# A change to a kernel

A Trainium2 kernel in raw Bass. Each change is traced through the code before it is run; then its result is given, and at the end why.

## The inputs

From the reference program:

~~~python
D_MODEL = 1024
BATCH = 1
SEQ = 256
DEPTH = 2
GRID_W = 64
CTX_LEN = 256
N_MIXERS = 2
EPS = 1e-6
N_MOD = 6
M_HEADS = 8
M_DK = 64
M_DV = 128
M_CHUNK = 64
M_CONV = 3
M_F_BIAS = 3.5
H_HEADS = 8
H_DK = 128
H_DV = 128
H_CHUNK = 32
FFN_HIDDEN = 2816
N_EXPERTS = 8
TOP_K = 2
EXPERT_HIDDEN = 2816
F32 = jnp.float32
kernel_name = 'hybrid_mlstm_hgrn2_moe_dit'
_drawn_inputs = setup_inputs
def setup_inputs(seed: int = 0) -> dict:
    key = jax.random.key(seed)
    keys = jax.random.split(key, 24)
    D = D_MODEL
    n_even = (DEPTH + 1) // 2
    n_odd = DEPTH // 2
    m_in = 2 * M_HEADS * M_DK + 2 * M_HEADS * M_DV + 4 * M_HEADS
    h_in = 3 * H_HEADS * H_DK + 2 * H_HEADS * H_DV
    def nrm(k, shape, scale):
        return jax.random.normal(k, shape, jnp.float32) * scale
    gate_offset = jnp.tile(jnp.array([0.0, M_F_BIAS, 0.0, M_F_BIAS], jnp.float32)[:, None], (1, M_HEADS))
    return {
        'x': nrm(keys[0], (BATCH, SEQ, D), 1.0),
        'c': nrm(keys[1], (BATCH, D), 1.0),
        'ctx': nrm(keys[2], (BATCH, CTX_LEN, D), 1.0),
        'c_ctx': nrm(keys[3], (D,), 1.0),
        'mod_w': nrm(keys[4], (DEPTH, D, N_MOD * D), 0.5 * D ** -0.5),
        'mod_b': nrm(keys[5], (DEPTH, N_MOD * D), 0.02),
        'norm_g': 1.0 + nrm(keys[6], (DEPTH, 4, D), 0.1),
        'm_w_in': nrm(keys[7], (n_even, D, m_in), D ** -0.5),
        'm_b_gate': gate_offset + nrm(keys[8], (n_even, 4, M_HEADS), 0.5),
        'm_w_conv': nrm(keys[9], (n_even, M_CONV, 2 * M_HEADS * M_DK), M_CONV ** -0.5),
        'm_g_head': 1.0 + nrm(keys[10], (n_even, M_HEADS * M_DV), 0.1),
        'm_w_out': nrm(keys[11], (n_even, M_HEADS * M_DV, D), (M_HEADS * M_DV) ** -0.5),
        'h_w_in': nrm(keys[12], (n_odd, D, h_in), D ** -0.5),
        'h_b_f': nrm(keys[13], (n_odd, 2, H_HEADS * H_DK), 0.1),
        'h_lb_raw': nrm(keys[14], (n_odd, 2, H_HEADS * H_DK), 1.0),
        'h_g_head': 1.0 + nrm(keys[15], (n_odd, H_HEADS * H_DV), 0.1),
        'h_w_out': nrm(keys[16], (n_odd, H_HEADS * H_DV, D), (H_HEADS * H_DV) ** -0.5),
        'f_w_gu': nrm(keys[17], (n_even, D, 2 * FFN_HIDDEN), D ** -0.5),
        'f_w_down': nrm(keys[18], (n_even, FFN_HIDDEN, D), FFN_HIDDEN ** -0.5),
        'e_w_router': nrm(keys[19], (n_odd, D, N_EXPERTS), D ** -0.5),
        'e_b_router': nrm(keys[20], (n_odd, N_EXPERTS), 0.01),
        'e_w_gu': nrm(keys[21], (n_odd, N_EXPERTS, D, 2 * EXPERT_HIDDEN), D ** -0.5),
        'e_w_down': nrm(keys[22], (n_odd, N_EXPERTS, EXPERT_HIDDEN, D), EXPERT_HIDDEN ** -0.5),
    }
def setup_inputs(seed=0):
    import zlib
    import numpy as np
    out = dict(_drawn_inputs(seed))
    spreads = {}
    factors = {'h_b_f': 2.876, 'e_b_router': 8.0}
    for name, (base, spread) in spreads.items():
        noise = np.random.default_rng([zlib.crc32(name.encode()), seed]).standard_normal(out[name].shape)
        drawn = base * np.exp(spread * noise) if base else spread * noise
        out[name] = jnp.asarray(drawn.astype(out[name].dtype))
    for name, factor in factors.items():
        out[name] = (out[name] * factor).astype(out[name].dtype)
    return out
~~~

## The kernel

This version passes the check below. Parts that the changes do not touch are left out, as marked.

~~~python
from contextlib import ExitStack
import concourse.bass as bass
from concourse import mybir
from concourse.alu_op_type import AluOpType as ALU
F32 = mybir.dt.float32
F32R = mybir.dt.float32r
I32 = mybir.dt.int32
U8 = mybir.dt.uint8
ACT = mybir.ActivationFunctionType
AX = mybir.AxisListType
P = 128
D = 1024
KD = D // P
# ... lines 14 to 16 left out
HALF = 512
# ... lines 18 to 26 left out
FC = FFN // P
F_GROUP = 8
# ... lines 29 to 54 left out
        self.engine, self.sem, self.n = engine, sem, 0
# ... lines 56 to 124 left out
class Background:
# ... lines 126 to 128 left out
    def __init__(self, k, sem):
# ... lines 130 to 133 left out
        self.first_op, self.first_step, self.gains_before = [0], [0], [0]
        for q in range(len(self.MODS)):
            n = len(self.streams(q))
            self.first_op.append(self.first_op[-1] + KD * n)
            self.first_step.append(self.first_step[-1] + (2 * n if self.is_gate(q) else 1))
            self.gains_before.append(self.gains_before[-1] + (n if self.is_gate(q) else 0))
        self.acc, self.bias_rows = {}, {}
# ... lines 141 to 167 left out
    def op(self, dve, i, n):
# ... lines 169 to 173 left out
        if c == 0:
            if n == 0:
                dve.wait_ge(self.bias_in, 16 * (q + 1))
                if q in self.ACC_BEFORE:
                    dve.wait_ge(self.summed, self.first_step[self.ACC_BEFORE[q] + 1])
        else:
            dve.wait_ge(self.used, self.ops_through(i - 1) - len(streams) + n + 1)
        self.nc.vector.scalar_tensor_tensor(out=self.acc[q][j], in0=self.slot(i), scalar=self.k.c_cols[:, c, j:j + 1],
                                            in1=self.bias_rows[q] if c == 0 else self.acc[q][j],
# ... lines 183 to 186 left out
    def sum(self, pe, q, n, bank, taken):
        k, streams = self.k, self.streams(q)
        pe.wait_ge(self.used, self.first_op[q + 1])
        if taken:
            pe.wait_ge(self.taken, taken)
        if self.is_gate(q):
            j, half = streams[n // 2], n % 2
            last = self.nc.tensor.matmul(k.ps[:, bank, :], k.ones[:, :], self.acc[q][j][:, half * HALF:(half + 1) * HALF],
                                         start=True, stop=True)
        else:
            for j in streams:
                for c in range(KD):
                    last = self.nc.tensor.matmul(k.ps[:, bank, 2 * c + j:2 * c + j + 1], self.acc[q][j][:, c * P:(c + 1) * P],
                                                 k.ones[:, 0:1], start=True, stop=True)
        last.then_inc(self.summed, 1)
    def take(self, dve, q, n, bank):
        k, streams = self.k, self.streams(q)
        layer, m = self.MODS[q]
        dve.wait_ge(self.summed, self.first_step[q] + n + 1)
        if self.is_gate(q):
            dve.wait_ge(self.gain_in, 16 * self.gains_before[q + 1])
            j, half = streams[n // 2], n % 2
            gate = k.gate[:, m // 3, j, half * HALF:(half + 1) * HALF]
            self.nc.vector.tensor_tensor(gate, gate, k.ps[:, bank, :], ALU.mult).then_inc(self.taken, 1)
        else:
            j0, j1 = streams[0], streams[-1] + 1
            self.nc.vector.tensor_copy(k.mod_cols[:, m, :, j0:j1],
                                       k.ps[:, bank, 0:2 * KD].rearrange("p (c j) -> p c j", j=2)[:, :, j0:j1]).then_inc(self.taken, 1)
    def scale(self, dve, q):
        layer, m = self.MODS[q]
        dve.wait_ge(self.taken, self.first_step[q + 1])
        return mod_scale(self.k, layer, m // 3)
class SideVector:
    def __init__(self, k, m):
# ... lines 221 to 223 left out
        self.added, self.summed, self.taken = k.sem("side_added"), k.sem("side_summed"), k.sem("side_taken")
# ... lines 225 to 227 left out
    def acc(self, j):
        return self.sums[:, j * D:(j + 1) * D]
    def load_bias(self, sp):
        sp.wait_ge(self.cleared, 1)
        for j in range(2):
            sp.dma_start(self.acc(j)[0:1, :], self.k.a["mod_b"][0:1, self.m * D:(self.m + 1) * D]).then_inc(self.bias_in, 16)
# ... lines 234 to 237 left out
    def multiply(self, act, n):
# ... lines 239 to 241 left out
        if n:
            act.wait_ge(self.added, n)
        self.nc.scalar.activation(self.product, self.slots[c % 2], ACT.Copy, scale=self.k.c_cols[:, c, j:j + 1]).then_inc(self.scaled, 1)
    def add_all(self, pool):
        pool.memset(self.sums, 0.0).then_inc(self.cleared, 1)
        pool.wait_ge(self.bias_in, 32)
        for n in range(2 * KD):
            if n >= 2:
                pool.wait_ge(self.added, n - 1)
            pool.wait_ge(self.scaled, n + 1)
            acc = self.acc(n % 2)
            pool.tensor_tensor(acc, acc, self.product, ALU.add).then_inc(self.added, 1)
    def sum(self, pe, bank):
        pe.wait_ge(self.added, 2 * KD)
        for j in range(2):
            for c in range(KD):
                last = self.nc.tensor.matmul(self.k.ps[:, bank, 2 * c + j:2 * c + j + 1], self.acc(j)[:, c * P:(c + 1) * P],
                                             self.k.ones[:, 0:1], start=True, stop=True)
        last.then_inc(self.summed, 1)
    def take(self, dve, bank):
        dve.wait_ge(self.summed, 1)
        self.nc.vector.tensor_copy(self.k.mod_cols[:, self.m, :, :],
                                   self.k.ps[:, bank, 0:2 * KD].rearrange("p (c j) -> p c j", j=2)).then_inc(self.taken, 1)
def mod_scale(k, layer, which):
    gain = k.vcol[:, (layer * 4 + 2 * which) * KD:(layer * 4 + 2 * which + 1) * KD]
# ... lines 267 to 273 stand in the diff
    c_in, rows_in, small_in = k.sem("c_in"), k.sem("rows_in"), k.sem("small_in")
    made, same_made, iota_made = k.sem("ones_made"), k.sem("same_made"), k.sem("iota_made")
    silu_done, lb_done, turned, c_turned = k.sem("silu_done"), k.sem("lb_done"), k.sem("rows_turned"), k.sem("c_turned")
    own, lb_ready, c_ready, cols_kept = k.sem("setup_chain"), k.sem("lb_ready"), k.sem("c_ready"), k.sem("cols_kept")
    first_in = [k.sem(f"first_in{n}") for n in range(FIRST)]
    row_ready, row_copied, cols_ready, scaled = (k.sem("first_" + n) for n in ("row_ready", "row_copied", "cols_ready", "scaled"))
    cols_added, vector_added = k.sem("first_cols_added"), k.sem("first_vector_added")
    vector_acc = k.junk.rearrange("p (j n) -> p j n", j=2)
# ... lines 282 to 284 left out
    rows = k.ex[0:2, 2 * D:3 * D].rearrange("p (b n) -> p b n", b=2)
    staged = [x.rearrange("p (c n) -> p c n", c=KD) for x in k.first_units]
    with nc.Block() as block:
        @block.sync
        def _(sp):
            def unit(n):
                for h in range(2):
                    source = a["mod_w"][0, h * HALF:(h + 1) * HALF, n * HALF:(n + 1) * HALF].rearrange("(k p) n -> p k n", p=P)
                    sp.dma_start(staged[n][:, 4 * h:4 * h + 4, :], source).then_inc(first_in[n], 16)
            sp.dma_start(k.crows[0:8, :], a["c_ctx"].rearrange("(k p) -> k p", p=P)).then_inc(c_in, 16)
            sp.dma_start(k.crows[8:16, :], a["c"][0].rearrange("(k p) -> k p", p=P)).then_inc(c_in, 16)
            unit(0)
            unit(1)
            unit(2)
            sp.dma_start(k.resid[:, 0:2, :], a["ctx"][0].rearrange("(t p) d -> p t d", p=P)).then_inc(k.x_in, 16)
            sp.dma_start(k.resid[:, 2:4, :], a["x"][0].rearrange("(t p) d -> p t d", p=P)).then_inc(k.x_in, 16)
            unit(3)
# ... lines 302 to 304 left out
        def _(pool):
            pool.memset(k.ones[:, :], 1.0).then_inc(made, 1)
            pool.wait_ge(made, 1)
            pool.affine_select(out=k.ident[:, :], in_=k.ones[:, :], compare_op=ALU.is_equal, fill=0.0, base=0,
                               pattern=[[-1, P]], channel_multiplier=1).then_inc(made, 1)
            pool.affine_select(out=k.before[:, :], in_=k.ones[:, :], compare_op=ALU.is_gt, fill=0.0, base=0,
                               pattern=[[1, P]], channel_multiplier=-1).then_inc(made, 1)
            pool.affine_select(out=k.after[:, :], in_=k.ones[:, :], compare_op=ALU.is_gt, fill=0.0, base=0,
# ... lines 313 to 315 left out
            for i in range(8):
                size, n = 2 ** i, P // 2 ** i
                view = same[:, i, :].rearrange("p (b l) -> p b l", l=size)
                pool.affine_select(out=view, in_=k.ones[:, :].rearrange("p (b l) -> p b l", l=size),
# ... lines 320 to 326 left out
        def _(act):
# ... lines 328 to 343 left out
            def copy_row(n):
                act.wait_ge(row_ready, n + 1)
                if n >= 2:
                    act.wait_ge(cols_ready, 1)
                nc.scalar.activation(rows[0:2, n % 2, :], k.ps[0:2, 2 + n % 2, :], ACT.Copy).then_inc(row_copied, 1)
# ... lines 349 to 356 left out
            for n in range(1, len(BY_ROW)):
                copy_row(n)
            act.wait_ge(scaled, 1)
            for n, c in enumerate(BANK_ORDER):
# ... lines 361 to 366 left out
        def _(pe):
            pe.wait_ge(made, 2)
            pe.wait_ge(silu_done, 1)
            nc.tensor.transpose(k.ps[:, 1, 0:16], k.crows[0:16, :], k.ident[0:16, 0:16]).then_inc(c_turned, 1)
            pe.wait_ge(rows_in, 112)
            nc.tensor.transpose(k.ps[:, 0, 0:120], k.vrows[0:120, :], k.ident[0:120, 0:120])
            nc.tensor.transpose(k.ps[:, 0, 128:144], k.brows[0:16, :], k.ident[0:16, 0:16])
            nc.tensor.transpose(k.ps[:, 0, 256:288], k.crows[0:32, :], k.ident[0:32, 0:32]).then_inc(turned, 1)
            def turn_row(n):
                pe.wait_ge(row_copied, n + 1)
                for c in range(4):
                    at = (4 * BY_ROW[n] + c) * 2
# ... lines 379 to 401 stand in the diff
            def turn_tokens(c):
                for i in range(NT):
                    last = nc.tensor.transpose(k.ps[:, c, i * P:(i + 1) * P], k.tok[:, i, c * P:(c + 1) * P], k.ident[:, :])
                last.then_inc(tok_turned, 1)
            pe.wait_ge(normed, NT)
# ... lines 407 to 414 stand in the diff
        @block.vector
        def _(dve):
            chain = Chain(dve, own)
            dve.wait_ge(c_turned, 1)
            nc.vector.tensor_copy(k.c_cols[:, :, :], k.ps[:, 1, 0:16].rearrange("p (j k) -> p k j", j=2)).then_inc(c_ready, 1)
# ... lines 420 to 429 left out
            for g, (src, dst) in enumerate(((0, 0), (16, 8), (8, 0), (24, 8))):
                nc.vector.tensor_copy(k.gate_sel[0:32, g, dst:dst + 8], k.ident[0:32, src:src + 8])
# ... lines 432 to 442 left out
            dve.wait_ge(first_in[BY_VECTOR], 32)
            for c in range(KD):
                for j in range(2):
                    weights, scalar, acc = staged[BY_VECTOR][:, c, :], k.c_cols[:, c, j:j + 1], vector_acc[:, j, :]
                    if c == 0:
                        dve.wait_ge(c_ready, 1)
                        nc.vector.tensor_scalar(acc, weights, scalar, None, ALU.mult).then_inc(vector_added, 1)
                    else:
                        dve.wait_ge(vector_added, 2 * (c - 1) + j + 1)
                        nc.vector.scalar_tensor_tensor(out=acc, in0=weights, scalar=scalar, in1=acc, op0=ALU.mult,
                                                       op1=ALU.add).then_inc(vector_added, 1)
            dve.wait_ge(root, 1)
            nc.vector.reciprocal(k.rstd[:, 0:NT], k.rms[:, 0:NT]).then_inc(recip, 1)
# ... lines 456 to 461 stand in the diff
                                    k.bias_col[:, 0:2 * KD].rearrange("p (m c) -> p m c", m=2).unsqueeze(3).to_broadcast([P, 2, KD, 2]),
                                    ALU.add).then_inc(cols_added, 1)
# ... lines 464 to 466 left out
            for n, c in enumerate(BANK_ORDER):
# ... lines 468 to 472 left out
def norm_in(k, name, which, tiles, column_major=False, u_cols=None):
# ... lines 474 to 486 left out
    with nc.Block() as block:
# ... lines 488 to 516 left out
        def _(pe):
            for n, i in enumerate(tiles):
                pe.wait_ge(normed, n + 1)
                for c in range(KD):
                    last = nc.tensor.transpose(k.ps[:, c, i * P:(i + 1) * P], k.tok[:, i, c * P:(c + 1) * P], k.ident[:, :])
# ... lines 522 to 539 left out
def residual_vector(k, dve, r, tiles, which, copies):
# ... lines 541 to 546 left out
    for n, i in enumerate(tiles):
# ... lines 548 to 551 left out
        nc.vector.tensor_tensor(k.resid[:, i, :], k.resid[:, i, :], k.tok[:, i, :], ALU.add).then_inc(r.added, 1)
def residual_sems(k, name, bank, ready_value):
    r = Names()
    r.bank, r.ready_value = bank, ready_value
    r.ready, r.copied_a, r.copied_b = k.sem(name + "_ready"), k.sem(name + "_copied_a"), k.sem(name + "_copied_b")
    r.squared, r.root, r.chain, r.added = (k.sem(f"{name}_{n}") for n in ("squared", "root", "chain", "added"))
    return r
class TileTail:
    def __init__(self, k, name, gate, norm, banks, u, column_major, t0=0):
        self.k, self.nc, self.gate, self.norm, self.banks, self.u, self.column_major = k, k.nc, gate, norm, banks, u, column_major
        (self.ready, self.squared, self.summed, self.root, self.added, self.squared2, self.root2, self.recip2, self.normed,
         self.turned, self.chain) = (k.sem(f"{name}_{n}") for n in ("ready", "squared", "summed", "root", "added", "squared2", "root2",
# ... lines 564 to 573 left out
    def squares_of_resid(self, act, i):
        k = self.k
        act.wait_ge(self.added, i - self.t0 + 1)
# ... lines 577 to 583 left out
    def into_resid(self, dve, i, parts):
# ... lines 585 to 588 left out
        for h, y in enumerate(parts):
            cols = slice(h * n, (h + 1) * n)
# ... lines 591 to 595 left out
        nc.vector.tensor_tensor(k.resid[:, i, :], k.resid[:, i, :], k.tok[:, i, :], ALU.add).then_inc(self.added, 1)
# ... lines 597 to 600 left out
    def turn(self, pe, i):
        k = self.k
        pe.wait_ge(self.normed, i - self.t0 + 1)
        for c in range(KD):
            last = self.nc.tensor.transpose(self.banks[:, i // 2, c // 4, i % 2, (c % 4) * P:(c % 4 + 1) * P], k.tok[:, i, c * P:(c + 1) * P],
                                            k.ident[:, :])
# ... lines 607 to 627 left out
class Pieces:
# ... lines 629 to 637 left out
    def by_rows(self, p):
        return self.kinds[p // 4] == "rows"
# ... lines 640 to 680 left out
def mlstm_in(k):
# ... lines 682 to 684 left out
    own, act_own, scan_ready, cols_ready = k.sem("m_chain"), k.sem("m_act_own"), k.sem("m_scan_ready"), k.sem("m_cols_ready")
# ... lines 686 to 691 left out
    bg = k.bg
# ... lines 693 to 695 left out
    with nc.Block() as block:
# ... lines 697 to 716 left out
        def _(pe):
# ... lines 718 to 757 left out
            for r in range(24):
# ... lines 759 to 770 left out
                if r == 19:
                    pe.wait_ge(bg.taken, bg.first_step[1])
                    side.sum(pe, 5)
                if r == 20:
# ... lines 775 to 779 left out
                    last.then_inc(cols_ready, 1)
        @block.scalar
        def _(act):
# ... lines 783 to 789 left out
            def copy(r):
# ... lines 791 to 798 left out
                else:
                    act.wait_ge(job_ready, r + 1)
                    if r == 18:
                        act.wait_ge(side.added, 2 * KD)
# ... lines 803 to 829 left out
        def _(dve):
# ... lines 831 to 885 left out
            dve.wait_ge(cols_ready, 1)
# ... lines 887 to 902 left out
def mlstm_heads(k):
    nc = k.nc
    scored, spread, weighed, probs = k.sem("a_scored"), k.sem("a_spread"), k.sem("a_weighed"), k.sem("a_probs")
    masked, summed, own, added = k.sem("a_masked"), k.sem("a_summed"), k.sem("a_chain"), k.sem("a_added")
# ... lines 907 to 909 left out
    part = k.ex[:, 4 * HALF:6 * HALF].rearrange("p (b t) -> p b t", b=2)
# ... lines 911 to 914 left out
        at = V_FIRST[d] + i * V_STEP
# ... lines 916 to 921 left out
    with nc.Block() as block:
# ... lines 923 to 969 left out
        def _(act):
            def squares_of(h):
                act.wait_ge(added, h + 1)
# ... lines 973 to 978 left out
            nc.scalar.activation(k.m_pick[0:16, :], k.ident[0:16, 0:16], ACT.Copy).then_inc(m_split, 1)
# ... lines 980 to 998 left out
        def _(dve):
# ... lines 1000 to 1015 left out
            def finish(n):
# ... lines 1017 to 1024 left out
                if n >= 2:
                    dve.wait_ge(added, n // 2)
                nc.vector.tensor_tensor(part[:, d, :].rearrange("p (i c) -> p i c", i=NT), out_values,
# ... lines 1028 to 1038 left out
        def _(pool):
            def add(h):
                pool.wait_ge(summed, 2 * h + 2)
                hv = k.tok[:, :, h * DV:(h + 1) * DV]
                pool.tensor_tensor(hv, part[:, 0, :].rearrange("p (i c) -> p i c", i=NT),
                                   part[:, 1, :].rearrange("p (i c) -> p i c", i=NT), ALU.add).then_inc(added, 1)
# ... lines 1045 to 1055 left out
def mixer_out(k, name, unit, tiles, gain0, gate_of, column_major, heads_scaled, u_next, vector=None):
    nc, s, u0 = k.nc, k.stream, k.plan[unit]
# ... lines 1058 to 1064 left out
    bg, scaled = k.bg, k.sem(name + "_scaled")
    w = Pieces(k, name, u0, ["rows"] * 2, [range(n_t), range(n_t, 2 * n_t)], first_half, k.out_parts[:2], k.out_parts[2:], late=late,
# ... lines 1067 to 1072 left out
    with nc.Block() as block:
# ... lines 1074 to 1087 left out
        def _(act):
            if heads_scaled:
# ... lines 1090 to 1093 left out
                act.wait_ge(squared, n_t)
                sums = head_sums(k, h, HEADS)
                nc.scalar.activation(sums, sums, ACT.Sqrt, bias=k.eps[:, 0:1], scale=1.0 / DV).then_inc(rooted, 1)
# ... lines 1097 to 1102 stand in the diff
            for h in range(HEADS):
                act.wait_ge(cols_copied, h + 1)
# ... lines 1105 to 1110 stand in the diff
                act.wait_ge(first_half, n + 1)
                if n:
                    act.wait_ge(first_squared, n)
# ... lines 1114 to 1139 left out
        def _(dve):
            def low(h):
                dve.wait_ge(w.u_high_done, h + 1)
                cols = slice(col0, col0 + width)
                nc.vector.tensor_tensor(k.u_low[:, h, cols], h_cols[:, h, cols], k.u_high[:, h, cols].bitcast(F32),
                                        ALU.subtract).then_inc(w.u_low_done, 1)
            def last_head():
                dve.wait_ge(rooted, 1)
                sums = head_sums(k, HEADS - 1, HEADS)
                nc.vector.reciprocal(sums, sums).then_inc(own, 1)
# ... lines 1150 to 1156 stand in the diff
                                            op=ALU.add, axis=AX.X).then_inc(own, 1)
            def later_heads():
                for n, i in enumerate(tiles):
# ... lines 1160 to 1163 left out
            for h in range(HEADS):
# ... lines 1165 to 1171 left out
                                               op0=ALU.mult, op1=ALU.mult).then_inc(cols_copied, 1)
                if h:
                    low(h - 1)
# ... lines 1175 to 1180 stand in the diff
                elif heads_scaled and h == 2:
                    scale_all(k, nc.vector, 4, HEADS - 1).then_inc(normed, 1)
                if vector and h in (3, 5):
# ... lines 1184 to 1198 left out
            if vector:
                bg.take(dve, vector, 0, 1)
# ... lines 1201 to 1207 left out
        def _(pe):
            def turn(h):
# ... lines 1210 to 1213 left out
                for n, i in enumerate(tiles):
                    last = nc.tensor.transpose(k.ps[:, 4 + h % 4, n * P:(n + 1) * P], k.tok[:, i, h * DV:(h + 1) * DV],
                                               k.ident[:, :])
# ... lines 1217 to 1247 left out
            if vector:
                pe.wait_ge(tail.added, 2)
                bg.sum(pe, vector, 0, 1, 0)
            for i in tiles:
                if vector and i == tiles[1]:
                    pe.wait_ge(bg.taken, bg.first_step[vector + 1])
                tail.turn(pe, i)
def feed_forward(k):
    nc, s, u0 = k.nc, k.stream, k.plan["f_up"]
    chunks = [min(F_GROUP, FC - f) for f in range(0, FC, F_GROUP)]
    units = [c // 2 + -(-c // 4) for c in chunks]
    per = 3 * F_GROUP
    last_g = len(chunks) - 1
    assert all(c == F_GROUP for c in chunks[:-1]) and units[0] % RING == 0 and per % W_BUFS == 0
# ... lines 1262 to 1288 left out
    for g, c in enumerate(chunks):
# ... lines 1290 to 1294 left out
    bg = k.bg
# ... lines 1296 to 1300 left out
    SUMS = {(1, 2): (2, ((0, 6), (1, 7)), 0), (1, 4): (2, ((2, 6), (3, 7)), bg.first_step[2] + 2),
            (1, 10): (3, ((0, 6),), bg.first_step[3]), (2, 2): (4, ((0, 6),), 0), (2, 10): (5, ((0, 6), (1, 7)), bg.first_step[5])}
    with nc.Block() as block:
        @block.sync
        def _(sp):
# ... lines 1306 to 1308 left out
            for at in range(sum(3 * c for c in chunks)):
# ... lines 1310 to 1313 left out
                if at == 2 * two_ops:
                    sp.wait_ge(bg.taken, bg.first_step[3])
                    bg.load_gain(sp, 5)
        @block.tensor
        def _(pe):
            pe.nop().then_inc(used, W_BUFS)
            def group(g, c):
                for p in range(2 * c):
# ... lines 1322 to 1336 left out
                    if (g, p) in SUMS:
                        m, steps_banks, taken = SUMS[g, p]
                        pe.wait_ge(y_added, (g + 1) * 8)
                        for n, bank in steps_banks:
                            bg.sum(pe, m, n, bank, taken)
                for f in range(LATE if g == last_g else c):
# ... lines 1343 to 1346 left out
                    for i in range(NT):
                        if f == 0 and i < 3:
                            pe.wait_ge(mult_done, g * F_GROUP + (2 + max(q for q in range(c) if q % 3 == i) + 1))
                        elif f == 0 and g:
                            pe.wait_ge(bg.taken, bg.first_step[4 if g == 1 else 6])
                        hh, hl = (h[:, f, i * P:(i + 1) * P] for h in (k.fh_high, k.fh_low))
                        for half in range(2):
                            cols = slice(half * HALF, (half + 1) * HALF)
# ... lines 1355 to 1361 left out
            def last_chunks(g, c):
                for i in range(NT):
                    for f in range(LATE, c):
# ... lines 1365 to 1369 left out
                        for half in range(2):
                            cols = slice(half * HALF, (half + 1) * HALF)
# ... lines 1372 to 1376 left out
            for g, c in enumerate(chunks):
                group(g, c)
            last_chunks(last_g, chunks[last_g])
            for i in range(NT):
                tail.turn(pe, i)
        def steps(split, post, g, c):
            for p in range(3 * c):
# ... lines 1384 to 1387 left out
                elif g < last_g:
                    split(g + 1, chunks[g + 1], p + W_BUFS - 3 * c)
# ... lines 1390 to 1392 left out
        def _(act):
# ... lines 1394 to 1399 left out
            def post(g, c, p):
# ... lines 1401 to 1405 left out
                elif 0 < p <= 2 * c and p % 2 == 0:
# ... lines 1407 to 1413 left out
            for g, c in enumerate(chunks):
# ... lines 1415 to 1436 left out
        def _(dve):
# ... lines 1438 to 1442 left out
            def post(g, c, p):
# ... lines 1444 to 1448 left out
                elif 0 < p <= 2 * c and p % 2 == 0:
# ... lines 1450 to 1453 left out
                elif p == 3 * c - 1 and g < last_g:
# ... lines 1455 to 1461 left out
            def post_and_mod(g, c, p):
# ... lines 1463 to 1468 left out
                if (g, p - 1) in SUMS:
                    m, steps_banks, _ = SUMS[g, p - 1]
                    for n, bank in steps_banks:
                        bg.take(dve, m, n, bank)
# ... lines 1473 to 1480 left out
            for g, c in enumerate(chunks):
# ... lines 1482 to 1496 left out
def hgrn_in(k):
# ... lines 1498 to 1509 left out
    units = 10
    jobs_of = [[n for n, job in enumerate(jobs) if job[0] == u] for u in range(units)]
# ... lines 1512 to 1518 stand in the diff
        return (copied_a, sum(by_act[:n + 1])) if by_act[n] else (copied_v, n + 1 - sum(by_act[:n + 1]))
    def jobs_after(p):
# ... lines 1521 to 1523 left out
    with nc.Block() as block:
# ... lines 1525 to 1537 left out
        def _(pe):
            for p in range(4 * units):
                u, q = p // 4, p % 4
                if p == 2:
# ... lines 1542 to 1549 stand in the diff
                for n in (jobs_of[u] if w.by_rows(p) else jobs_after(p)):
                    _, kind, i = jobs[n]
                    rows = kind in ("f_row", "v")
                    out = k.ps[:, n % BANKS, 0:HALF if rows else LAT]
                    if chunks[0] == 0 and n >= BANKS:
                        pe.wait_ge(*freed(n - BANKS))
                    for c in chunks:
                        if n == 0:
                            pe.wait_ge(w.u_low_done, c + 1)
                        m = c - chunks[0]
                        if rows:
# ... lines 1561 to 1567 left out
                        if kind == "f_row" and c == KD - 1:
                            if n == 0:
                                pe.wait_ge(lb_in, 32)
                            nc.tensor.matmul(out, k.ones[0:1, :], bias_row[0:1, u * HALF:(u + 1) * HALF], start=False, stop=False)
# ... lines 1572 to 1577 left out
        def _(act):
            def take(n):
                u, kind, i = jobs[n]
                if not by_act[n]:
                    return
                act.wait_ge(ready, n + 1)
                if kind == "f_row":
                    dst = k.f_rows[:, i, u * HALF:(u + 1) * HALF]
                    nc.scalar.activation(dst, k.ps[:, n % BANKS, :], ACT.Sigmoid).then_inc(copied_a, 1)
                elif kind == "f_col":
                    c = (u % 2) * 4 + i
                    col = (u // 2) * KD + c
                    nc.scalar.activation(k.f_cols[:, u // 2, c, :], k.ps[:, n % BANKS, 0:LAT], ACT.Sigmoid,
                                         bias=k.vcol[:, 104 + col:105 + col]).then_inc(copied_a, 1)
                else:
                    c = (u - 8) * 4 + i
                    nc.scalar.activation(k.g_cols(c), k.ps[:, n % BANKS, 0:LAT], ACT.Sigmoid).then_inc(copied_a, 1)
# ... lines 1595 to 1597 left out
            for p in range(4 * units):
                for n in jobs_after(p):
                    take(n)
                w.split_high(act, p + 2)
                if p == LOG_AT:
# ... lines 1603 to 1611 left out
        def _(dve):
            chain = Chain(dve, own)
            def take(n):
                u, kind, i = jobs[n]
                if kind == "f_row":
                    dve.wait_ge(*freed(n))
                    f = k.f_rows[:, i, u * HALF:(u + 1) * HALF]
                    kk = k.k_rows[:, i, u * HALF:(u + 1) * HALF]
                    chain.link(nc.vector.scalar_tensor_tensor(out=kk, in0=f, scalar=-1.0, in1=lb[:, u * HALF:(u + 1) * HALF],
                                                              op0=ALU.add, op1=ALU.mult))
                    chain.link(nc.vector.tensor_tensor(f, f, kk, ALU.subtract))
                    chain.link(nc.vector.tensor_scalar(kk, f, -1.0, 1.0, ALU.mult, ALU.add))
                    nc.vector.tensor_scalar(f, f, 2.0 ** -63, None, ALU.max).then_inc(f_made, 2)
                elif kind == "f_col":
                    dve.wait_ge(*freed(n))
                    c = (u % 2) * 4 + i
                    col = (u // 2) * KD + c
                    f = k.f_cols[:, u // 2, c, :]
                    nc.vector.tensor_scalar(f, f, k.lb_rest[:, col:col + 1], k.lb_col[:, col:col + 1], ALU.mult, ALU.add)
                elif kind == "v":
                    dve.wait_ge(ready, n + 1)
                    nc.vector.tensor_copy(k.v_rows[:, i, (u - 4) * HALF:(u - 3) * HALF], k.ps[:, n % BANKS, :]).then_inc(copied_v, 1)
                elif kind == "q":
                    dve.wait_ge(ready, n + 1)
                    nc.vector.tensor_copy(k.q_cols[:, (u - 6) * 4 + i, :], k.ps[:, n % BANKS, 0:LAT]).then_inc(copied_v, 1)
# ... lines 1637 to 1644 left out
            for p in range(4 * units):
# ... lines 1646 to 1650 left out
                for n in jobs_after(p):
                    take(n)
                if banks_first:
                    w.split_low(dve, p + 2)
                if p == 2:
                    bg.take(dve, 6, 0, 7)
                if p in items_at:
                    bg.item(dve, items_at[p])
# ... lines 1659 to 1666 stand in the diff
    paired, taken, k_grown_a, cross_taken = (k.sem("hp_" + n) for n in ("paired", "taken", "k_grown_a", "cross_taken"))
    joined = k.sem("hp_joined")
    summed, decayed, scaled, stated, copied = (k.sem("hp_" + n) for n in ("summed", "decayed", "scaled", "stated", "copied"))
# ... lines 1670 to 1689 left out
    with nc.Block() as block:
        @block.tensor
        def _(pe):
            def decay_sum(j):
                d, half, i = jobs[j]
                cols = slice(d * D + half * HALF, d * D + (half + 1) * HALF)
# ... lines 1696 to 1699 left out
                elif j >= 2:
                    pe.wait_ge(decayed, j - 1)
                last = nc.tensor.matmul(k.ps[:, 6 + j % 2, :], own[:, :], k.f_rows[:, i, cols], start=True, stop=not other)
                if other:
                    last = nc.tensor.matmul(k.ps[:, 6 + j % 2, :], k.ones[:, :], k.f_rows[:, 1 - i, cols], start=False, stop=True)
# ... lines 1705 to 1716 left out
            for level in range(-1, LEVELS + 1):
                for g in range(2):
# ... lines 1719 to 1728 left out
                    elif BLOCKS < level < TOP:
                        pe.wait_ge(k_grown, 2 * (n - 3))
                    elif level == TOP:
# ... lines 1732 to 1734 left out
                    for i in range(2):
                        bank = bank_of(n, i)
                        for q in range(G):
                            h = G * g + q
                            out = k.ps[:, bank, q * P:(q + 1) * P]
                            t = slice(i * P, (i + 1) * P)
# ... lines 1741 to 1743 left out
                            elif level <= BLOCKS:
                                size = 2 ** level
                                last = nc.tensor.matmul(out, k.joined[:, h, t], both(q_f, h, i, size), start=True, stop=True)
                            elif level < LEVELS:
# ... lines 1748 to 1757 left out
                    if n in sum_turn:
                        decay_sum(sum_turn.index(n))
                    if n in state_turn:
                        state_sum(state_turn.index(n))
        @block.vector
        def _(dve):
# ... lines 1764 to 1767 left out
            def take(level, g):
                n = (level + 1) * 2 + g
                for i in range(2):
                    bank = bank_of(n, i)
                    dve.wait_ge(paired, 2 * n + i + 1)
                    src = k.ps[:, bank, :].rearrange("p (h t) -> p h t", h=G)
                    near = k.pair_near[:, g, i, :, :]
                    if level < 0:
                        nc.vector.tensor_tensor(near, src, k.ident[:, :].unsqueeze(1).to_broadcast([P, G, P]),
                                                ALU.mult).then_inc(taken, 1)
                    else:
                        dve.wait_ge(taken, 2 * (turn_of(n) - 2) + i + 1)
                        nc.vector.copy_predicated(near, k.level_mask[:, min(level, BLOCKS), :].unsqueeze(1).to_broadcast([P, G, P]),
                                                  src).then_inc(taken, 1)
            def decay_by(j):
                d, half, i = jobs[j]
                cols = slice(d * D + half * HALF, d * D + (half + 1) * HALF)
# ... lines 1785 to 1809 left out
            for g in range(2):
                take(-1, g)
            for level in range(LEVELS + 1):
                for g in range(2):
                    grow(level, g)
                    if level < BLOCKS or level == TOP:
                        take(level, g)
                    n = (level + 1) * 2 + g
                    if n - 2 in sum_turn:
                        decay_by(sum_turn.index(n - 2))
        @block.scalar
        def _(act):
            for g in range(2):
                for d in range(2):
                    nc.scalar.activation(k_f[:, d, G * g:G * g + G, :], ends[:, d, G * g:G * g + G, :], ACT.Identity,
                                         bias=k.ones[:, 0:1], scale=-1.0).then_inc(k_made, 1)
# ... lines 1826 to 1829 left out
            for level in range(LEVELS):
                size = 2 ** level
                for g in range(2):
# ... lines 1833 to 1836 left out
                    elif not level:
# ... lines 1838 to 1933 left out
def routing(k):
# ... lines 1935 to 1941 left out
    with nc.Block() as block:
        @block.tensor
        def _(pe):
# ... lines 1945 to 1955 left out
            nc.tensor.matmul(k.ps[:, 1, 16:24], k.ones[:, :], SEL[:, 1, :], start=False, stop=True).then_inc(placed, 1)
# ... lines 1957 to 2031 left out
def experts(k):
    nc = k.nc
    S = Names()
    S.settled = k.sem("e_settled")
    S.used, S.high_done, S.low_done = k.sem("e_used"), k.e_high_done, k.e_low_done
    S.silu_ready, S.hid_done = k.sem("e_silu_ready"), k.sem("e_hid_done")
    S.places_ready, S.gathered = k.sem("e_places_ready"), k.sem("e_gathered")
    S.rows_copied, S.list_turned = k.sem("e_rows_copied"), k.sem("e_list_turned")
    S.list_made, S.list_made_a = k.sem("e_list_made"), k.sem("e_list_made_a")
    S.list_high, S.list_low = k.sem("e_list_high"), k.sem("e_list_low")
    S.pturned, S.pcopied, S.pcleared = (k.sem("e_" + n) for n in ("pturned", "pcopied", "pcleared"))
    S.hturned, S.hid_high, S.hid_low = k.sem("e_hturned"), k.sem("e_hid_high"), k.sem("e_hid_low")
    S.y_high, S.y_low, S.scattered, S.added = (k.sem("e_" + n) for n in ("y_high", "y_low", "scattered", "added"))
# ... lines 2045 to 2063 left out
    with nc.Block() as block:
# ... lines 2065 to 2081 left out
        def _(pe):
# ... lines 2083 to 2108 left out
            def scatter(y_count, add_count, half):
                pe.wait_ge(S.y_low, y_count)
                pe.wait_ge(S.added, add_count + 1)
# ... lines 2112 to 2116 left out
            def turn_places(it, adds, e):
                pe.wait_ge(S.added, adds + 5)
# ... lines 2119 to 2174 left out
        def _(act):
# ... lines 2176 to 2185 left out
            def take(m):
                act.wait_ge(S.list_turned, m + 1)
                for c in range(KD // 2, KD):
                    last = nc.scalar.activation(k.list_raw[:, c, :], k.ps[:, 5, (c % 4) * P:(c % 4 + 1) * P], ACT.Identity,
                                                bias=k.mod_cols[:, 3, c, 1:2], scale=k.mod_scale[:, 1, c, 1:2])
                last.then_inc(S.list_made_a, 1)
# ... lines 2192 to 2241 left out
        def _(dve):
            dve.nop().then_inc(S.hid_done, 2)
            dve.nop().then_inc(S.silu_ready, 2)
            dve.nop().then_inc(S.added, 1)
# ... lines 2246 to 2255 left out
            def take(m):
                dve.wait_ge(S.list_turned, m + 1)
                for c in range(KD // 2):
                    last = nc.vector.tensor_scalar(k.list_raw[:, c, :], k.ps[:, 4, c * P:(c + 1) * P],
                                                   k.mod_scale[:, 1, c, 1:2], k.mod_cols[:, 3, c, 1:2], ALU.mult, ALU.add)
                last.then_inc(S.list_made, 1)
# ... lines 2262 to 2277 left out
            def add(count, half):
                for i in range(2):
                    dve.wait_ge(S.scattered, count + i + 2)
                    part = k.acc[:, i, half * HALF:(half + 1) * HALF]
                    nc.vector.tensor_tensor(part, part, k.ps[:, 6 + i, :], ALU.add).then_inc(S.added, 1)
# ... lines 2283 to 2320 left out
def finish(k):
    nc = k.nc
    squared, root, gated, scaled, added, stored = (k.sem("out_" + n) for n in ("squared", "root", "gated", "scaled", "added", "stored"))
    with nc.Block() as block:
        @block.scalar
        def _(act):
            for i in range(2):
                nc.scalar.activation(k.junk[:, :], k.acc[:, i, :], ACT.Square, accum_out=k.ssq[:, i:i + 1]).then_inc(squared, 1)
# ... lines 2329 to 2331 left out
        def _(dve):
            for i in range(2):
                nc.vector.tensor_tensor(k.tok[:, 2 + i, :], k.acc[:, i, :], k.gate[:, 1, 1, :], ALU.mult).then_inc(gated, 1)
            for i in range(2):
# ... lines 2336 to 2339 left out
                nc.vector.scalar_tensor_tensor(out=k.resid[:, 2 + i, :], in0=k.tok[:, 2 + i, :], scalar=k.rstd[:, i:i + 1],
                                               in1=k.resid[:, 2 + i, :], op0=ALU.mult, op1=ALU.add).then_inc(added, 1)
        @block.sync
        def _(sp):
            for i in range(2):
                sp.wait_ge(added, i + 1)
# ... lines 2346 to 2364 left out
        k.ones, k.ident, k.before, k.after = (sb(n, [P, P]) for n in ("ones", "ident", "before", "after"))
# ... lines 2366 to 2373 left out
        k.c_cols, k.bias_col = sb("c_cols", [P, KD, 2]), sb("bias_col", [P, 2 * KD])
# ... lines 2375 to 2387 left out
        def at(name, words, first, dtype=F32):
# ... lines 2389 to 2427 left out
        k.acc = k.tok[:, 0:2, :]
# ... lines 2429 to 2440 left out
        k.ps = stack.enter_context(nc.psum_tensor("ps", [P, 8, HALF], F32))
# ... lines 2442 to 2446 left out
        k.bg = Background(k, lambda name: stack.enter_context(nc.semaphore(name)))
        near, far = ({j: bg_area[:, (2 + j) * D:(3 + j) * D] for j in range(2)}, {j: k.ex[:, (2 + j) * D:(3 + j) * D] for j in range(2)})
        k.bg.acc = {q: far if q in (3, 5) else {1: near[0]} if q >= 6 else near for q in range(9)}
        k.bias_zero = k.gate[:, 1, 0, :]
        k.bg.bias_rows = {q: k.bias_zero if q < 2 else k.junk if q < 7 else near[1] for q in range(9)}
# ... lines 2452 to 2527 left out
~~~

## The check

Each version is built for the chip and then run in the instruction-level simulator with its race detector on. The run must end, and the outputs must be finite and agree with the reference within bounds. A version can fail by a data race, a semaphore race, a deadlock, NaN or inf, wrong values, a read of memory that it has not written, or a refusal by the build. The simulator fills memory that was never written with NaN and refuses most reads of bytes that still belong to an earlier tile. The race detector takes semaphore waits and drains, with what follows from them, as order. Queue order serves between TensorE's matmuls and transposes, except in the row-tile case below; on another engine it does not order a compute instruction's write after an earlier compute instruction's read, whatever the distance. It also counts as data races, when nothing orders them, two engines on one PSUM bank and 32-partition quadrant, reads included; two matmuls from different row tiles of one tiling mode into one bank and quadrant; and two Pool instructions in which different Q7 cores both read or both write the same 16 partitions, the cores being counted from each operand's start partition. A wait on an engine's compute instruction covers its earlier compute instructions. Most reads of SBUF or PSUM bytes last written under another tensor's name are refused, padding included.

## Change 1, to the kernel above

~~~diff
--- before.py
+++ after.py
@@ -267,7 +267,7 @@
     return k.nc.vector.scalar_tensor_tensor(out=k.mod_scale[:, which, :, :], in0=k.mod_cols[:, 1 + 3 * which, :, :], scalar=1.0,
                                             in1=gain.unsqueeze(2).to_broadcast([P, KD, 2]), op0=ALU.add, op1=ALU.mult)
 FIRST = 4
-BY_ROW, BY_VECTOR = (0, 2, 3), 1
+BY_ROW, BY_VECTOR, SHARED, SHARE = (0, 2, 3), 1, 3, 4
 BANK_ORDER = (0, 1, 5, 6, 7, 2, 3, 4)
 def opening(k):
     nc, a = k.nc, k.a
@@ -379,23 +379,24 @@
                     last = nc.tensor.matmul(k.ps[:, 4, at:at + 2], rows[0:2, n % 2, c * P:(c + 1) * P], k.ident[0:2, 0:2],
                                             start=True, stop=True)
                 last.then_inc(cols_ready, 1)
-            def sum_vector():
-                pe.wait_ge(vector_added, 2 * KD)
+            def sum_vector(unit, added):
+                pe.wait_ge(vector_added, added)
                 for c in range(4):
                     for j in range(2):
-                        at = (4 * BY_VECTOR + c) * 2 + j
+                        at = (4 * unit + c) * 2 + j
                         last = nc.tensor.matmul(k.ps[:, 4, at:at + 1], vector_acc[:, j, c * P:(c + 1) * P], k.ones[:, 0:1],
                                                 start=True, stop=True)
                 last.then_inc(cols_ready, 1)
             pe.wait_ge(c_ready, 1)
             for n, unit in enumerate(BY_ROW):
                 if n >= 2:
-                    sum_vector()
+                    sum_vector(BY_VECTOR, 2 * KD)
                     pe.wait_ge(row_copied, n - 1)
                 pe.wait_ge(first_in[unit], 32)
-                for c in range(KD):
+                chunks = KD - SHARE if unit == SHARED else KD
+                for c in range(chunks):
                     last = nc.tensor.matmul(k.ps[0:2, 2 + n % 2, :], k.c_cols[:, c, :], staged[unit][:, c, :],
-                                            start=(c == 0), stop=(c == KD - 1))
+                                            start=(c == 0), stop=(c == chunks - 1))
                     if c == 3 and n:
                         turn_row(n - 1)
                 last.then_inc(row_ready, 1)
@@ -407,8 +408,18 @@
             pe.wait_ge(cols_kept, 3)
             for c in BANK_ORDER[:5]:
                 turn_tokens(c)
-            turn_row(len(BY_ROW) - 1)
-            for c in BANK_ORDER[5:]:
+            for c in BANK_ORDER[5:7]:
+                turn_tokens(c)
+            pe.wait_ge(row_copied, len(BY_ROW))
+            pe.wait_ge(vector_added, 2 * KD + 2 * SHARE)
+            for c in range(4):
+                at = (4 * SHARED + c) * 2
+                part = slice(c * P, (c + 1) * P)
+                nc.tensor.matmul(k.ps[:, 4, at:at + 2], rows[0:2, (len(BY_ROW) - 1) % 2, part], k.ident[0:2, 0:2], start=True, stop=False)
+                nc.tensor.matmul(k.ps[:, 4, at:at + 1], vector_acc[:, 0, part], k.ones[:, 0:1], start=False, stop=False)
+                last = nc.tensor.matmul(k.ps[:, 4, at + 1:at + 2], vector_acc[:, 1, part], k.ones[:, 0:1], start=False, stop=True)
+            last.then_inc(cols_ready, 1)
+            for c in BANK_ORDER[7:]:
                 if c == 4:
                     pe.wait_ge(cols_added, 1)
                 turn_tokens(c)
@@ -456,6 +467,18 @@
             dve.wait_ge(recip, 1)
             for i in range(NT):
                 nc.vector.tensor_scalar(k.tok[:, i, :], k.resid[:, i, :], k.rstd[:, i:i + 1], None, ALU.mult).then_inc(normed, 1)
+            dve.wait_ge(first_in[SHARED], 32)
+            dve.wait_ge(cols_ready, 2)
+            for m in range(SHARE):
+                c = KD - SHARE + m
+                for j in range(2):
+                    weights, scalar, acc = staged[SHARED][:, c, :], k.c_cols[:, c, j:j + 1], vector_acc[:, j, :]
+                    if m == 0:
+                        nc.vector.tensor_scalar(acc, weights, scalar, None, ALU.mult).then_inc(vector_added, 1)
+                    else:
+                        dve.wait_ge(vector_added, 2 * (KD + m - 1) + j + 1)
+                        nc.vector.scalar_tensor_tensor(out=acc, in0=weights, scalar=scalar, in1=acc, op0=ALU.mult,
+                                                       op1=ALU.add).then_inc(vector_added, 1)
             dve.wait_ge(cols_ready, FIRST)
             nc.vector.tensor_tensor(k.mod_cols[:, 0:2, :, :],
                                     k.ps[:, 4, 0:4 * KD].rearrange("p (m c j) -> p m c j", m=2, j=2),
@@ -1097,6 +1120,7 @@
             else:
                 for n, i in enumerate(tiles):
                     nc.scalar.activation(k.sq[:, n, 0:HALF], k.tok[:, i, HALF:D], ACT.Square).then_inc(squared, 1)
+            def roots_of_later_heads():
                 for n in range(n_t):
                     act.wait_ge(own, n + 1)
                     nc.scalar.activation(sums_of(n), sums_of(n), ACT.Sqrt, bias=k.eps[:, 0:1], scale=1.0 / DV).then_inc(rooted, 1)
@@ -1105,6 +1129,8 @@
                 nc.scalar.activation(k.u_high[:, h, col0:col0 + width], h_cols[:, h, col0:col0 + width], ACT.Copy).then_inc(w.u_high_done, 1)
                 if h in split_behind:
                     w.split_high(act, split_behind.index(h))
+                if not heads_scaled and h == 1:
+                    roots_of_later_heads()
             for p in range(len(split_behind), w.count):
                 w.split_high(act, p)
             for n, i in enumerate(tiles):
@@ -1150,7 +1176,7 @@
                 dve.wait_ge(own, 1)
                 heads = k.tok[:, :, (HEADS - 1) * DV:HEADS * DV]
                 nc.vector.tensor_tensor(heads, heads, sums.to_broadcast([P, NT, DV]), ALU.mult).then_inc(normed, 1)
-            if not heads_scaled:
+            def sums_of_later_heads():
                 for n in range(n_t):
                     dve.wait_ge(squared, n + 1)
                     nc.vector.tensor_reduce(out=sums_of(n), in_=k.sq[:, n, 0:HALF].rearrange("p (h c) -> p h c", h=HEADS // 2),
@@ -1175,6 +1201,8 @@
                 if h in split_behind:
                     w.split_low(dve, split_behind.index(h))
                 if not heads_scaled and h == 1:
+                    sums_of_later_heads()
+                if not heads_scaled and h == 2:
                     later_heads()
                 if heads_scaled and h == 1:
                     last_head()
@@ -1512,7 +1540,7 @@
     w = Pieces(k, "h", u0, ["rows"] * 6 + ["columns"] * 4, jobs_of, ready, k.h_high, k.h_low, k.u_turned)
     by_act = [j[1] != "v" and j[1] != "q" for j in jobs]
     BANKS = 7
-    LOG_AT = 20
+    LOG_AT, LAST_SUMS = 20, (22, 26)
     bg = k.bg
     items_at = {p: 54 + p if p < 10 else 52 + p for p in (*range(2, 10), *range(12, 20))}
     def freed(n):
@@ -1542,8 +1570,9 @@
                     bg.sum(pe, 6, 0, 7, 0)
                 elif p == 12:
                     bg.sum(pe, 7, 0, 7, bg.first_step[7])
-                elif p in (22, 23):
-                    bg.sum(pe, 8, p - 22, 7, bg.first_step[8] + p - 22)
+                elif p in LAST_SUMS:
+                    n = LAST_SUMS.index(p)
+                    bg.sum(pe, 8, n, 7, bg.first_step[8] + n)
                 pe.wait_ge(w.low_done, p + 1)
                 wh, wl = w.parts(p)
                 chunks = range(2 * q, 2 * q + 2) if w.by_rows(p) else range(KD)
@@ -1659,8 +1688,8 @@
                 if p == 12:
                     bg.take(dve, 7, 0, 7)
                     bg.scale(dve, 7)
-                if p in (22, 23):
-                    bg.take(dve, 8, p - 22, 7)
+                if p in LAST_SUMS:
+                    bg.take(dve, 8, LAST_SUMS.index(p), 7)
 def hgrn_pairs(k):
     nc = k.nc
     q_made, k_made, q_grown, k_grown, ends_made = (k.sem("hp_" + n) for n in ("q_made", "k_made", "q_grown", "k_grown", "ends_made"))
~~~

### Trace

1. Hunks in order.
 - Constants: adds SHARED=3, SHARE=4.
 - `sum_vector(unit, added)` is parametrised. The row matmuls for unit 3 run 4 chunks instead of 8 (banks 2/3, `row_ready`).
 - PE tail: `turn_tokens` for banks 2 and 3 moves ahead of the last row's turn. That turn is now written out with three matmuls per column pair in bank 4, and it waits on `row_copied` 3 and `vector_added` 24.
 - DVE: a second use of `vector_acc` (k.junk) for chunks 4..7 of `staged[3]`, with `vector_added` 17..24.
 - mixer_out ACT: the Sqrt of the later heads moves into the h loop, after h==1.
 - mixer_out DVE: the reduces move after h==1 and `later_heads` after h==2 (`own`, `rooted`, `squared`).
 - hgrn_in: the sums of mod 8 run at p=22 and p=26 instead of 22 and 23 (PE and DVE, bank 7).

2. Row loop on PE. BY_ROW is (0,2,3).
 - n=0 accumulates unit 0 in bank 2.
 - n=1 accumulates unit 2 in bank 3, and `turn_row(0)` at c==3 raises `cols_ready` to 1.
 - n=2 first runs `sum_vector(BY_VECTOR, 2 * KD)`, which waits for 16 and raises `cols_ready` to 2. It then runs `pe.wait_ge(row_copied, n - 1)`, which is 1, so bank 2 is free of copy 0. Unit 3 goes into bank 2 with `chunks = KD - SHARE`, which is 4: c=0 start, c=3 stop.
 - At c==3, `turn_row(1)` still fires, because 3 is in range(4). It waits `row_copied` 2 and raises `cols_ready` to 3. `last` is not disturbed, since `turn_row` has its own local; `last.then_inc(row_ready, 1)` goes on the bank 2 matmul.
 The counts hold, and `row_ready` 3 is reached.

3. Accumulator reuse on DVE. Does `tensor_scalar(acc, ...)` at m==0 overwrite `vector_acc` while PE still reads it? It follows `dve.wait_ge(cols_ready, 2)`, and step 2 shows that value 2 is the last matmul of `sum_vector`. PE matmuls complete in program order, so both halves have been read.
 For m=1 the wait is 2*(8+0)+j+1, that is 17 or 18, which matches the m==0 increments after the first 16. For m=3 it is 21 or 22. The total is 24, equal to PE's `2 * KD + 2 * SHARE`.
 `first_in[SHARED]` is waited to 32. Rotation of the DVE order: of DVE, `cols_ready` 2 needs only earlier work (up to the first 16 adds), so no cycle appears.

4. The three-way accumulation in bank 4. Take c=0: at = 24. The first matmul, with start=True, writes columns 24:26 on 128 partitions and clears the bank's bits, then sets those of 24 and 25. The next two add to 24 and 25 without start. The next c clears the bits again, but its predecessor's sums are complete and the data stays. The PSUM page says `first_mm` clears bits, not data, so columns of units 0..2 survive.
 The stop flag of column `at` is False on its last matmul; that page says last_mm has no observable effect. `rows` slot (3-1)%2 = 0 is what `copy_row(2)` writes. The values agree: the row part covers chunks 0..3 and the vector part 4..7.
 `last.then_inc(cols_ready, 1)` gives 4 = FIRST, which DVE waits for. `turn_tokens(4)` still waits `cols_added`.

5. The moved token turns. BANK_ORDER[5:7] is (2, 3). Before the change `turn_row(2)` stood ahead of them, and its first line is `pe.wait_ge(row_copied, n + 1)`, which is 3. Who reads bank 2 last? `copy_row(2)` on ACT: `nc.scalar.activation(rows[0:2, n % 2, :], k.ps[0:2, 2 + n % 2, :], ...)` with n=2 reads k.ps[0:2, 2, :].
 Now `turn_tokens(2)` writes k.ps[:, 2, 0:512] on all 128 partitions, and `pe.wait_ge(row_copied, len(BY_ROW))` stands after it. The question is whether another wait orders the ACT read before that write.

6. Waits PE has made by then that could bear on it: `row_copied` 2 (from `turn_row(1)`), `normed` NT, `cols_kept` 3.
 - `row_copied` 2 covers copies 0 and 1. So bank 3, read by copy 1, is safe. Copy 2 is the third increment and is not covered.
 - `normed` is incremented on DVE after `recip`, which follows `dve.wait_ge(root, 1)`. `root` comes from the ACT queue, in lines left out. It cannot come after `act.wait_ge(scaled, 1)`: by its name and place `scaled` needs DVE past `cols_ready` FIRST, which follows `normed`, so that would close a cycle. The printed lines from the `for n in range(1, len(BY_ROW)): copy_row(n)` loop to that wait hold nothing else, so `root` is issued ahead of copies 1 and 2. A wait on an engine's compute instruction covers its earlier compute instructions, not later ones.
 - `cols_kept` is incremented in left-out lines. If from ACT, the same argument puts it ahead of the loop. If from DVE, it would carry copy 2 only if DVE had first waited on `row_copied` 3 or on something that follows it, and no printed DVE line ahead of the `cols_ready` FIRST wait does.
 So the ACT read of bank 2, quadrant 0, and the PE transposes into it are unordered. Copy 2 itself waits `row_ready` 3, which orders it only after PE's accumulation, not before the transposes. In time the copy would probably finish first, but between two engines the detector takes only waits and drains, with what follows from them, as order. This is a race on data and a PSUM bank conflict.

7. mixer_out. With `heads_scaled` false, ACT at h==1 waits `own` n+1. DVE gives these in `sums_of_later_heads` at its own h==1, after `cols_copied` 2, `low(0)` (needs `u_high_done` 1, ACT h=0) and `split_low` (whose ACT half precedes `roots_of_later_heads`). ACT at h==1 needs only `cols_copied` 2. No cycle. `later_heads` at h==2 then meets `rooted`, which ACT raises without any h==2 work. Heads 4 and above are turned after it; DVE at h=2 and h=3 needs turns of unscaled heads only. The `squared` increments remain ahead of the loop on ACT. This closes on the printed lines.

8. hgrn_in. `LAST_SUMS.index(p)` gives 0 at 22 and 1 at 26, both below 40. PE at p=26 waits `bg.first_step[8] + 1`; the take at DVE's p=22 supplies it. PE reaches p=26 only through `low_done`, which DVE raises two pieces ahead, so DVE's p=26 take waits on a sum that PE can issue after `low_done` 26, raised at DVE p=23. No cycle. Bank 7 lies outside the job banks 0..6. Whether later lines reuse the accumulator area between 23 and 26 stands in left-out code.

9. Weighing. The changed counts, the second accumulator use, the mixed accumulation, and the moves in mixer_out and hgrn_in close. The reordering in the opening leaves bank 2 without the `row_copied` 3 wait that used to stand ahead of its overwrite. The forecast is that the race detector reports ACT's `copy_row(2)` read against PE's `turn_tokens(2)`, in the first block, ahead of anything else.

Verdict before the run: it fails with a data race (chance of passing: 6 in 100).

### Result

The version failed with a data race.

~~~text
PsumBankConflict: PSUM bank conflict (core 0): PE WRITE(ps) and the earlier Activation READ(ps) both use PSUM bank 2, partitions 0-31, and nothing orders them: the earlier instruction is Activation instruction #23 and engine PE is only synchronized with Activation instructions through #22.
Prior Instruction I-164 : ACT Activation wait:S[first_cols_ready]>=1 out=[dt.float32@ex_set+2048:[[4096, 2], [1, 512]]] in=[dt.float32@ps_set+1024:[[4096, 2], [1, 512]], 0, 1, 0] func=ActivationFunctionType.Copy  update:S[first_row_copied]++1
Current Instruction I-253 :  PE Matmult out=[dt.float32@ps_set+1024:[[4096, 128], [1, 128]]] in=[dt.float32@ident_set:[[128, 128], [1, 128]], dt.float32@tok_set+256:[[4096, 128], [1, 128]]] start_tensor_calc=True stop_tensor_calc=True is_transpose=True tile_size=(128, 128) tile_position=(0, 0) 
~~~

## Trying a fix

Step 6 found this fault. Activation instruction #23, the Activation I-164, is `copy_row(2)` reading bank 2, partitions 0-31. PE Matmult I-253 is the first transpose of `turn_tokens(2)`. PE is ordered only through Activation #22, so `row_copied` 3 must be waited for before `BANK_ORDER[5:7]` is turned.

~~~diff
--- before.py
+++ after.py
@@ -409,7 +409,7 @@
             for c in BANK_ORDER[:5]:
                 turn_tokens(c)
+            pe.wait_ge(row_copied, len(BY_ROW))
             for c in BANK_ORDER[5:7]:
                 turn_tokens(c)
-            pe.wait_ge(row_copied, len(BY_ROW))
             pe.wait_ge(vector_added, 2 * KD + 2 * SHARE)
             for c in range(4):
~~~

The moved wait puts `copy_row(2)` ahead of every transpose into bank 2 and still ahead of the matmuls that read `rows`. It adds no cycle: that copy needs only `row_ready` 3 and `cols_ready` 1, both raised earlier on PE. No count changes. What remains is a fault the first one hid, likely in left-out code: another user of `k.junk`, or a load over `staged[3]` that does not wait for DVE's later reads. A pass is the likelier outcome. Chance of passing: 77 in 100.

The patched version passed the check.

The pass confirms that the wait for 3 cures the fault; the patched version was not run on a chip. `copy_row(2)` can no longer overlap the turns of banks 2 and 3. The wait has to stand before bank 2's turns, and bank 3's follow them in `BANK_ORDER`. The forecast's risks about `k.junk` and `staged[3]` rested on left-out lines, and the check reported neither. No hunk was tested alone.

## Why change 1 failed

In the kernel before the change, `turn_row(len(BY_ROW) - 1)` stood ahead of these banks, and its opening `pe.wait_ge(row_copied, n + 1)` protected bank 2.

The rule comes from the check, and the Trainium skill's page on PSUM agrees: a TensorE write and a ScalarE read in one bank and quadrant at once raise an error, and the read mostly gets wrong data. A chip would be harmed if the two overlapped, or if the copy read after the transposes had overwritten its row. Five banks of transposes come first, so either is unlikely (inferred, not run).

The trace in hindsight. The forecast was right. Steps 5 and 6 decided it, and both hold. Recounted: `BANK_ORDER[5:7]` is (2, 3), `at` starts at 24, the m=3 waits are 21 and 22, and `vector_added` ends at 24.

In step 6, placing `root` ahead of the copies and `cols_kept` without copy 2 rested on left-out lines; the message shows that no wait of PE, those two included, covered copy 2. Steps 7 and 8 rested partly on left-out lines (head order, accumulator reuse). The patched version keeps those hunks, so the check found no fault in them.

To carry over. When a helper call that opens with a wait is replaced by written-out lines and other work is moved ahead of it, list which buffers and PSUM banks that wait protected, and check that it, or another wait that covers the same instruction, still precedes the first access to each that relied on it.
